# A change to a kernel

A Trainium2 kernel in Tile. Each change is traced through the code before it is run; then its result is given, and at the end why.

## The reference

~~~python
import numpy as np
def setup_inputs():
    batch, n_heads, seq_len, head_dim = 4, 8, 1024, 64
    return {
        "q": np.random.randn(batch, n_heads, seq_len, head_dim).astype(np.float32) * 0.1,
        "k": np.random.randn(batch, n_heads, seq_len, head_dim).astype(np.float32) * 0.1,
        "v": np.random.randn(batch, n_heads, seq_len, head_dim).astype(np.float32) * 0.1,
        "bias": np.random.randn(1, 1, seq_len, seq_len).astype(np.float32) * 0.1,
    }
def reference(q: np.ndarray, k: np.ndarray, v: np.ndarray, bias: np.ndarray) -> np.ndarray:
    head_dim = q.shape[-1]
    scale = 1.0 / np.sqrt(head_dim)
    scores = scale * np.matmul(q, k.transpose(0, 1, 3, 2))
    scores = scores + bias
    scores_max = np.max(scores, axis=-1, keepdims=True)
    attn = np.exp(scores - scores_max) / (np.sum(np.exp(scores - scores_max), axis=-1, keepdims=True) + 1e-8)
    return np.matmul(attn, v).astype(np.float32)
import numpy as _np_drawn
_drawn = setup_inputs
def setup_inputs():
    _np_drawn.random.seed(101306910)
    return _drawn()
~~~

## The kernel

This version passes the check below.

~~~python
from contextlib import ExitStack
import concourse.bass as bass
import concourse.tile as tile
from concourse import mybir
from concourse.masks import make_identity
from concourse._compat import with_exitstack
F32 = mybir.dt.float32
BF = mybir.dt.bfloat16
ACTF = mybir.ActivationFunctionType
ALU = mybir.AluOpType
@with_exitstack
def kernel_body(
    ctx: ExitStack,
    tc: tile.TileContext,
    q: bass.AP,
    k: bass.AP,
    v: bass.AP,
    bias: bass.AP,
    out: bass.AP,
):
    nc = tc.nc
    B, H, S, D = q.shape
    P = 128
    NCH = S // P
    D1 = D + 1
    NP = B * H // 2
    scale = 1.0 / (D ** 0.5)
    HQ = S // 2
    QC = NCH // 2
    qf = q.rearrange("b (g t) (p c) d -> (b g) p t (c d)", t=2, p=P)
    kf = k.rearrange("b (g t) (p c) d -> (b g) p t (c d)", t=2, p=P)
    vf = v.rearrange("b (g t) (p c) d -> (b g) p t c d", t=2, p=P)
    of = out.rearrange("b h (p c) d -> (b h) p c d", p=P)
    bf_ = bias.rearrange("a b (p c) k -> p (a b c) k", p=P)
    consts = ctx.enter_context(tc.tile_pool(name="consts", bufs=1))
    raw = ctx.enter_context(tc.tile_pool(name="raw", bufs=3))
    kvp = ctx.enter_context(tc.tile_pool(name="kvp", bufs=3))
    ep = ctx.enter_context(tc.tile_pool(name="ep", bufs=12))
    op = ctx.enter_context(tc.tile_pool(name="op", bufs=2))
    small = ctx.enter_context(tc.tile_pool(name="small", bufs=4))
    ps_s = ctx.enter_context(tc.tile_pool(name="ps_s", bufs=2, space=bass.MemoryType.PSUM))
    ps_x = ctx.enter_context(tc.tile_pool(name="ps_x", bufs=1, space=bass.MemoryType.PSUM))
    ident = consts.tile([P, P], BF)
    warm = consts.tile([P, 1], F32)
    btraw = consts.tile([P, NCH, S], BF)
    eb = consts.tile([P, 2, NCH, HQ], BF)
    mask = consts.tile([P, 2, S], BF)
    vall = consts.tile([P, 2 * NP, NCH, D1], BF)
    k0f = consts.tile([P, 2, QC, D], F32)
    q0f = consts.tile([P, 2, QC, D], F32)
    zeros = consts.tile([P, HQ], BF)
    raws = {}
    trs = {}
    def load_qk(pr):
        qr = raw.tile([P, 2, NCH, D], BF, name="qr")
        kr = raw.tile([P, 2, NCH, D], BF, name="kr")
        nc.gpsimd.dma_start(out=kr.rearrange("p t c d -> p t (c d)"), in_=kf[pr])
        nc.gpsimd.dma_start(out=qr.rearrange("p t c d -> p t (c d)"), in_=qf[pr])
        raws[pr] = (qr, kr)
    def load_v(pr):
        for t in range(2):
            nc.gpsimd.dma_start(out=vall[:, 2 * pr + t, :, :D], in_=vf[pr, :, t])
    def transpose(pr, which):
        transpose_pe(pr, which)()
    def transpose_pe(pr, which):
        src = raws[pr][which]
        px = ps_x.tile([P, NCH, P], BF, tag="xb" if pr < 2 and which else "xa", name="px")
        for c in range(NCH):
            for t in range(2):
                nc.tensor.transpose(px[t * D:(t + 1) * D, c, :], src[:, t, c, :], ident[:])
        def copy():
            if which == 0:
                dst = kvp.tile([P, 2, NCH * P], BF, name="qT")
                nc.vector.tensor_tensor(
                    dst[:], px.rearrange("p c q -> p (c q)").unsqueeze(1).to_broadcast([P, 2, NCH * P]),
                    mask[:], op=ALU.mult)
            else:
                dst = kvp.tile([P, NCH, P], BF, name="kT")
                nc.vector.tensor_copy(dst[:], px[:])
            trs[(pr, which)] = dst
        return copy
    banks = [(pr, h, qh, kc) for pr in range(NP) for qh in range(2) for kc in range(NCH) for h in range(2)]
    NB = len(banks)
    slots = [list(range(1))] + [list(range(i, min(i + 3, NB))) for i in range(1, NB, 3)]
    NS = len(slots)
    ET = 6
    etiles = {}
    def e_at(b, n):
        b = b + 2
        if b // ET not in etiles:
            etiles[b // ET] = ep.tile([P, ET, HQ], BF, name="E")
        return etiles[b // ET][:, b % ET:b % ET + n, :]
    def s_slot(g):
        ps = ps_s.tile([P, 3, HQ], F32, tag="s", name="ps")
        sl = slots[g]
        n = len(sl)
        for j, b in enumerate(sl):
            pr, h, qh, kc = banks[b]
            qT, kT = trs[(pr, 0)], trs[(pr, 1)]
            nc.tensor.matmul(ps[:, j, :], kT[:, kc, :], qT[:, h, qh * HQ:(qh + 1) * HQ],
                             start=True, stop=True)
        nc.scalar.activation(e_at(sl[0], n), ps[:, :n, :], ACTF.Exp, scale=scale)
    def b_slot(qh, kcs):
        ps = ps_s.tile([P, 3, 2 * HQ], BF, tag="s", name="pb")
        for j, kc in enumerate(kcs):
            for i in range(QC):
                nc.tensor.transpose(ps[:, j, i * P:(i + 1) * P],
                                    btraw[:, qh * QC + i, :].rearrange("p (kp kc) -> p kc kp", kc=NCH)[:, kc, :],
                                    ident[:])
        n = len(kcs)
        nc.scalar.activation(eb[:, qh, kcs[0]:kcs[0] + n, :], ps[:, :n, :HQ], ACTF.Exp)
    def mul_pair(b, n=2):
        pr, h, qh, kc = banks[b]
        e = e_at(b, n)
        nc.vector.tensor_tensor(e, e, eb[:, qh, kc:kc + 1, :].to_broadcast([P, n, HQ]), op=ALU.mult)
    oalls = {}
    po = {}
    def av_bank(b):
        pr, h, qh, kc = banks[b]
        if kc == 0:
            po[h] = ps_x.tile([P, QC, D1], F32, tag="xa" if h == 0 else "xb", name="po")
        acc = po[h]
        e = e_at(b, 1)
        for i in range(QC):
            nc.tensor.matmul(acc[:, i, :], e[:, 0, i * P:(i + 1) * P], vall[:, 2 * pr + h, kc, :],
                             start=(kc == 0 and i == 0), stop=(kc == NCH - 1), skip_group_check=True)
        if kc < NCH - 1:
            return None
        def evac():
            if qh == 0:
                oalls[h] = op.tile([P, NCH, D], F32, tag=f"o{h}", name="oall")
            oall = oalls[h]
            rs = small.tile([P, QC, 1], F32, name="rs")
            nc.vector.reciprocal(rs[:], acc[:, :, D:D1])
            nc.vector.tensor_tensor(oall[:, qh * QC:(qh + 1) * QC, :], acc[:, :, :D],
                                    rs[:].to_broadcast([P, QC, D]), op=ALU.mult)
            if qh == 1:
                nc.sync.dma_start(out=of[2 * pr + h], in_=oall[:])
        return evac
    av_order = []
    for u in range(0, NB, 16):
        av_order += [u + 2 * i for i in range(8)] + [u + 2 * i + 1 for i in range(8)]
    with tc.manual_schedule():
        nc.sync.dma_start(out=k0f.rearrange("p t c d -> p t (c d)"), in_=kf[0][:, :, :QC * D])
        nc.scalar.dma_start(out=q0f.rearrange("p t c d -> p t (c d)"), in_=qf[0][:, :, :QC * D])
        nc.vector.memset(warm[:], 0.0)
        nc.vector.memset(zeros[:], 0.0)
        nc.scalar.activation(warm[:], warm[:], ACTF.Exp)
        make_identity(nc, ident[:])
        qr0 = raw.tile([P, 2, NCH, D], BF, name="qr")
        kr0 = raw.tile([P, 2, NCH, D], BF, name="kr")
        raws[0] = (qr0, kr0)
        nc.gpsimd.dma_start(out=kr0[:, :, QC:, :].rearrange("p t c d -> p t (c d)"), in_=kf[0][:, :, QC * D:])
        nc.gpsimd.dma_start(out=qr0[:, :, QC:, :].rearrange("p t c d -> p t (c d)"), in_=qf[0][:, :, QC * D:])
        nc.gpsimd.dma_start(out=btraw[:, :QC, :], in_=bf_[:, :QC, :])
        for t in range(2):
            for u in range(2):
                nc.vector.memset(mask[t * D:(t + 1) * D, u, :], 1.0 if t == u else 0.0)
        nc.vector.memset(vall[:, :, :, D:D1], 1.0)
        load_v(0)
        load_qk(1)
        nc.gpsimd.dma_start(out=btraw[:, QC:, :], in_=bf_[:, QC:, :])
        load_v(1)
        load_qk(2)
        wm = ps_s.tile([P, 3, HQ], F32, tag="s", name="wm")
        for i in range(8):
            nc.tensor.matmul(wm[:, i % 3, :], zeros[:, :P], zeros[:], start=True, stop=True)
        nc.scalar.copy(kr0[:, :, :QC, :], k0f[:])
        nc.vector.tensor_copy(qr0[:, :, :QC, :], q0f[:])
        kT0 = kvp.tile([P, NCH, P], BF, name="kT")
        qT0 = kvp.tile([P, 2, NCH * P], BF, name="qT")
        trs[(0, 0)], trs[(0, 1)] = qT0, kT0
        def first(half):
            cs = slice(half * QC, (half + 1) * QC)
            pk = ps_x.tile([P, QC, P], BF, tag="xb", name="pk")
            pq = ps_x.tile([P, QC, P], BF, tag="xa", name="pq")
            for px, which in ((pk, 1), (pq, 0)):
                for c in range(QC):
                    for t in range(2):
                        nc.tensor.transpose(px[t * D:(t + 1) * D, c, :], raws[0][which][:, t, half * QC + c, :], ident[:])
            if half == 0:
                nc.scalar.copy(kT0[:, cs, :], pk[:])
            else:
                nc.vector.tensor_copy(kT0[:, cs, :], pk[:])
            qs = slice(half * HQ, (half + 1) * HQ)
            nc.vector.tensor_tensor(qT0[:, :, qs],
                                    pq.rearrange("p c q -> p (c q)").unsqueeze(1).to_broadcast([P, 2, HQ]),
                                    mask[:, :, qs], op=ALU.mult)
        first(0)
        s_slot(0)
        order = [("S", g) for g in range(1, NS)]
        halves = [(0, 1, 2), (3, 4, 5), (6, 7)]
        for at, x in ((5, (0, halves[0])), (7, (0, halves[1])), (9, (0, halves[2])),
                      (11, (1, halves[0])), (13, (1, halves[1])), (15, (1, halves[2]))):
            order.insert(at, ("B",) + x)
        mul_done = {}
        eb_have = set()
        mul_next = 0
        exp_b = 1
        av_next = 0
        pend_t = []
        for pr in range(2, NP):
            pend_t += [(pr, 0, (pr - 2) * 32 + 8), (pr, 1, (pr - 2) * 32 + 24)]
        LAG = 3
        def muls(n):
            nonlocal mul_next
            while n and mul_next < NB:
                pr, h, qh, kc = banks[mul_next]
                w = 2
                if mul_next + w > exp_b or (qh, kc) not in eb_have:
                    break
                mul_pair(mul_next, w)
                for b in range(mul_next, mul_next + w):
                    mul_done[b] = step
                mul_next += w
                n -= 1
        t_wait = None
        for step, item in enumerate(order):
            if item[0] == "S":
                g = item[1]
                s_slot(g)
                new_b = slots[g][-1] + 1
            else:
                b_slot(item[1], item[2])
                new_b = exp_b
            late = []
            if step == 1:
                first(1)
            if step == 8:
                transpose(1, 1)
                transpose(1, 0)
                load_qk(3)
            quota = 4 if (exp_b - av_next) > 18 else 3
            if t_wait is not None and step >= t_wait:
                pr, which, _ = pend_t.pop(0)
                late.append(transpose_pe(pr, which))
                t_wait = None
                quota = 1
                if which == 1:
                    if pr + 2 < NP:
                        load_qk(pr + 2)
                    load_v(pr)
            while quota and av_next < NB:
                b = av_order[av_next]
                if mul_done.get(b, 10 ** 9) > step - LAG:
                    break
                e = av_bank(b)
                if e:
                    late.append(e)
                av_next += 1
                quota -= 1
                if pend_t and av_next == pend_t[0][2]:
                    t_wait = step + 2
            muls(1)
            for f in late:
                f()
            muls(2)
            exp_b = new_b
            if item[0] == "B":
                for kc in item[2]:
                    eb_have.add((item[1], kc))
        while av_next < NB:
            muls(1)
            b = av_order[av_next]
            while mul_next <= b:
                muls(1)
            e = av_bank(b)
            if e:
                e()
            av_next += 1
_INS = ['q', 'k', 'v', 'bias']
_OUTS = [((4, 8, 1024, 64), 'float32')]
def kernel(**inputs):
    import numpy as _np
    import concourse.bacc as _bacc
    import concourse.tile as _tile
    from concourse import mybir as _mybir
    from concourse.bass_utils import run_bass_kernel_spmd as _run
    nc = _bacc.Bacc("TRN2", target_bir_lowering=False, num_devices=1)
    arrays, args = {}, []
    for name in _INS:
        a = _np.ascontiguousarray(inputs[name])
        if a.dtype.kind in "iu":
            a = a.astype(_np.int64)
        arrays[f"in_{name}_dram"] = a
        args.append(nc.dram_tensor(f"in_{name}_dram", a.shape, _mybir.dt.from_np(a.dtype), kind="ExternalInput").ap())
    for i, (shape, dtype) in enumerate(_OUTS):
        dt = _mybir.dt.from_np(_np.dtype(dtype))
        args.append(nc.dram_tensor(f"out_{i}_dram", shape, dt, kind="ExternalOutput").ap())
    with _tile.TileContext(nc) as tc:
        kernel_body(tc, *args)
    r = _run(nc, [arrays], core_ids=[0])
    got = tuple(r.results[0][f"out_{i}_dram"] for i in range(len(_OUTS)))
    return got[0]
~~~

## The check

Each version is built for the chip and then run in the instruction-level simulator with its race detector on. The run must end, and the outputs must be finite and agree with the reference within bounds. A version can fail by a data race, a semaphore race, a deadlock, NaN or inf, wrong values, a read of memory that it has not written, or a refusal by the build. The simulator fills memory that was never written with NaN and refuses most reads of bytes that still belong to an earlier tile. Tile gives a tile its slot at its first write; tiles of one tag take their slots in the order in which the code first writes them, while other ready work may be reordered; a deadlock over slots is found when the kernel is built. The race detector takes semaphore waits and drains, with what follows from them, as order. Queue order serves between TensorE's matmuls and transposes, except in the row-tile case below; on another engine it does not order a compute instruction's write after an earlier compute instruction's read, whatever the distance. It also counts as data races, when nothing orders them, two engines on one PSUM bank and 32-partition quadrant, reads included; two matmuls from different row tiles of one tiling mode into one bank and quadrant; and two Pool instructions in which different Q7 cores both read or both write the same 16 partitions, the cores being counted from each operand's start partition. A wait on an engine's compute instruction covers its earlier compute instructions. Most reads of SBUF or PSUM bytes last written under another tensor's name are refused, padding included.

## Change 1, to the kernel above

~~~diff
--- before.py
+++ after.py
@@ -44,10 +44,10 @@
     warm = consts.tile([P, 1], F32)
     btraw = consts.tile([P, NCH, S], BF)
     eb = consts.tile([P, 2, NCH, HQ], BF)
-    mask = consts.tile([P, 2, S], BF)
+    mask = consts.tile([P, 2, HQ], BF)
     vall = consts.tile([P, 2 * NP, NCH, D1], BF)
     k0f = consts.tile([P, 2, QC, D], F32)
-    q0f = consts.tile([P, 2, QC, D], F32)
+    q0f = [consts.tile([P, QC, D], F32, name=f"q0f{t}") for t in range(2)]
     zeros = consts.tile([P, HQ], BF)
     raws = {}
     trs = {}
@@ -60,33 +60,31 @@
     def load_v(pr):
         for t in range(2):
             nc.gpsimd.dma_start(out=vall[:, 2 * pr + t, :, :D], in_=vf[pr, :, t])
-    def transpose(pr, which):
-        transpose_pe(pr, which)()
-    def transpose_pe(pr, which):
+    def transpose_pe(pr, which, half, tag):
         src = raws[pr][which]
-        px = ps_x.tile([P, NCH, P], BF, tag="xb" if pr < 2 and which else "xa", name="px")
-        for c in range(NCH):
+        px = ps_x.tile([P, QC, P], BF, tag=tag, name="px")
+        for c in range(QC):
             for t in range(2):
-                nc.tensor.transpose(px[t * D:(t + 1) * D, c, :], src[:, t, c, :], ident[:])
+                nc.tensor.transpose(px[t * D:(t + 1) * D, c, :], src[:, t, half * QC + c, :], ident[:])
+        if (pr, which) not in trs:
+            trs[(pr, which)] = (kvp.tile([P, NCH, P], BF, name="kT") if which else
+                                kvp.tile([P, 2, NCH * P], BF, name="qT"))
+        dst = trs[(pr, which)]
         def copy():
             if which == 0:
-                dst = kvp.tile([P, 2, NCH * P], BF, name="qT")
-                nc.vector.tensor_tensor(
-                    dst[:], px.rearrange("p c q -> p (c q)").unsqueeze(1).to_broadcast([P, 2, NCH * P]),
-                    mask[:], op=ALU.mult)
+                nc.vector.tensor_tensor(dst[:, :, half * HQ:(half + 1) * HQ],
+                                        px.rearrange("p c q -> p (c q)").unsqueeze(1).to_broadcast([P, 2, HQ]),
+                                        mask[:], op=ALU.mult)
             else:
-                dst = kvp.tile([P, NCH, P], BF, name="kT")
-                nc.vector.tensor_copy(dst[:], px[:])
-            trs[(pr, which)] = dst
+                nc.vector.tensor_copy(dst[:, half * QC:(half + 1) * QC, :], px[:])
         return copy
     banks = [(pr, h, qh, kc) for pr in range(NP) for qh in range(2) for kc in range(NCH) for h in range(2)]
     NB = len(banks)
-    slots = [list(range(1))] + [list(range(i, min(i + 3, NB))) for i in range(1, NB, 3)]
+    slots = [[0], [1, 2]] + [list(range(i, min(i + 3, NB))) for i in range(3, NB, 3)]
     NS = len(slots)
     ET = 6
     etiles = {}
     def e_at(b, n):
-        b = b + 2
         if b // ET not in etiles:
             etiles[b // ET] = ep.tile([P, ET, HQ], BF, name="E")
         return etiles[b // ET][:, b % ET:b % ET + n, :]
@@ -100,15 +98,14 @@
             nc.tensor.matmul(ps[:, j, :], kT[:, kc, :], qT[:, h, qh * HQ:(qh + 1) * HQ],
                              start=True, stop=True)
         nc.scalar.activation(e_at(sl[0], n), ps[:, :n, :], ACTF.Exp, scale=scale)
-    def b_slot(qh, kcs):
-        ps = ps_s.tile([P, 3, 2 * HQ], BF, tag="s", name="pb")
-        for j, kc in enumerate(kcs):
+    def b_slot(qh, k0):
+        ps = ps_s.tile([P, 3, 2 * HQ], BF, tag="s", name="pb").rearrange("p b (j q) -> p (b j) q", j=2)
+        for j in range(4):
             for i in range(QC):
                 nc.tensor.transpose(ps[:, j, i * P:(i + 1) * P],
-                                    btraw[:, qh * QC + i, :].rearrange("p (kp kc) -> p kc kp", kc=NCH)[:, kc, :],
+                                    btraw[:, qh * QC + i, :].rearrange("p (kp kc) -> p kc kp", kc=NCH)[:, k0 + j, :],
                                     ident[:])
-        n = len(kcs)
-        nc.scalar.activation(eb[:, qh, kcs[0]:kcs[0] + n, :], ps[:, :n, :HQ], ACTF.Exp)
+        nc.scalar.activation(eb[:, qh, k0:k0 + 4, :], ps[:, :4, :], ACTF.Exp)
     def mul_pair(b, n=2):
         pr, h, qh, kc = banks[b]
         e = e_at(b, n)
@@ -141,8 +138,10 @@
     for u in range(0, NB, 16):
         av_order += [u + 2 * i for i in range(8)] + [u + 2 * i + 1 for i in range(8)]
     with tc.manual_schedule():
-        nc.sync.dma_start(out=k0f.rearrange("p t c d -> p t (c d)"), in_=kf[0][:, :, :QC * D])
-        nc.scalar.dma_start(out=q0f.rearrange("p t c d -> p t (c d)"), in_=qf[0][:, :, :QC * D])
+        nc.sync.dma_start(out=k0f[:, :, :2].rearrange("p t c d -> p t (c d)"), in_=kf[0][:, :, :2 * D])
+        nc.scalar.dma_start(out=q0f[0].rearrange("p c d -> p (c d)"), in_=qf[0][:, 0, :QC * D])
+        nc.sync.dma_start(out=q0f[1].rearrange("p c d -> p (c d)"), in_=qf[0][:, 1, :QC * D])
+        nc.sync.dma_start(out=k0f[:, :, 2:].rearrange("p t c d -> p t (c d)"), in_=kf[0][:, :, 2 * D:QC * D])
         nc.vector.memset(warm[:], 0.0)
         nc.vector.memset(zeros[:], 0.0)
         nc.scalar.activation(warm[:], warm[:], ACTF.Exp)
@@ -150,13 +149,16 @@
         qr0 = raw.tile([P, 2, NCH, D], BF, name="qr")
         kr0 = raw.tile([P, 2, NCH, D], BF, name="kr")
         raws[0] = (qr0, kr0)
+        kT0 = kvp.tile([P, NCH, P], BF, name="kT")
+        qT0 = kvp.tile([P, 2, NCH * P], BF, name="qT")
+        trs[(0, 0)], trs[(0, 1)] = qT0, kT0
         nc.gpsimd.dma_start(out=kr0[:, :, QC:, :].rearrange("p t c d -> p t (c d)"), in_=kf[0][:, :, QC * D:])
         nc.gpsimd.dma_start(out=qr0[:, :, QC:, :].rearrange("p t c d -> p t (c d)"), in_=qf[0][:, :, QC * D:])
         nc.gpsimd.dma_start(out=btraw[:, :QC, :], in_=bf_[:, :QC, :])
         for t in range(2):
+            nc.vector.memset(qT0[t * D:(t + 1) * D, 1 - t, :HQ], 0.0)
             for u in range(2):
                 nc.vector.memset(mask[t * D:(t + 1) * D, u, :], 1.0 if t == u else 0.0)
-        nc.vector.memset(vall[:, :, :, D:D1], 1.0)
         load_v(0)
         load_qk(1)
         nc.gpsimd.dma_start(out=btraw[:, QC:, :], in_=bf_[:, QC:, :])
@@ -165,42 +167,41 @@
         wm = ps_s.tile([P, 3, HQ], F32, tag="s", name="wm")
         for i in range(8):
             nc.tensor.matmul(wm[:, i % 3, :], zeros[:, :P], zeros[:], start=True, stop=True)
-        nc.scalar.copy(kr0[:, :, :QC, :], k0f[:])
-        nc.vector.tensor_copy(qr0[:, :, :QC, :], q0f[:])
-        kT0 = kvp.tile([P, NCH, P], BF, name="kT")
-        qT0 = kvp.tile([P, 2, NCH * P], BF, name="qT")
-        trs[(0, 0)], trs[(0, 1)] = qT0, kT0
-        def first(half):
-            cs = slice(half * QC, (half + 1) * QC)
-            pk = ps_x.tile([P, QC, P], BF, tag="xb", name="pk")
-            pq = ps_x.tile([P, QC, P], BF, tag="xa", name="pq")
-            for px, which in ((pk, 1), (pq, 0)):
-                for c in range(QC):
-                    for t in range(2):
-                        nc.tensor.transpose(px[t * D:(t + 1) * D, c, :], raws[0][which][:, t, half * QC + c, :], ident[:])
-            if half == 0:
-                nc.scalar.copy(kT0[:, cs, :], pk[:])
-            else:
-                nc.vector.tensor_copy(kT0[:, cs, :], pk[:])
-            qs = slice(half * HQ, (half + 1) * HQ)
-            nc.vector.tensor_tensor(qT0[:, :, qs],
-                                    pq.rearrange("p c q -> p (c q)").unsqueeze(1).to_broadcast([P, 2, HQ]),
-                                    mask[:, :, qs], op=ALU.mult)
-        first(0)
+        def k_first(c0, cast, copy):
+            cs = slice(c0, c0 + 2)
+            cast(kr0[:, :, cs, :], k0f[:, :, cs, :])
+            px = ps_x.tile([P, 2, P], BF, tag="xb", name="px")
+            for c in range(2):
+                for t in range(2):
+                    nc.tensor.transpose(px[t * D:(t + 1) * D, c, :], kr0[:, t, c0 + c, :], ident[:])
+            copy(kT0[:, cs, :], px[:])
+        def q_first(t, copy):
+            nc.vector.tensor_copy(qr0[:, t, :QC, :], q0f[t][:])
+            px = ps_x.tile([P, QC, P], BF, tag="xa", name="px")
+            for c in range(QC):
+                nc.tensor.transpose(px[t * D:(t + 1) * D, c, :], qr0[:, t, c, :], ident[:])
+            copy(qT0[t * D:(t + 1) * D, t, :HQ], px[t * D:(t + 1) * D, :, :].rearrange("p c q -> p (c q)"))
+        k_first(0, nc.scalar.copy, nc.scalar.copy)
+        q_first(0, nc.vector.tensor_copy)
         s_slot(0)
-        order = [("S", g) for g in range(1, NS)]
-        halves = [(0, 1, 2), (3, 4, 5), (6, 7)]
-        for at, x in ((5, (0, halves[0])), (7, (0, halves[1])), (9, (0, halves[2])),
-                      (11, (1, halves[0])), (13, (1, halves[1])), (15, (1, halves[2]))):
+        q_first(1, nc.vector.tensor_copy)
+        s_slot(1)
+        k_first(2, nc.vector.tensor_copy, nc.vector.tensor_copy)
+        nc.vector.memset(vall[:, :, :, D:D1], 1.0)
+        order = [("S", g) for g in range(2, NS)]
+        for at, x in ((5, (0, 0)), (7, (0, 4)), (11, (1, 0)), (13, (1, 4))):
             order.insert(at, ("B",) + x)
+        early = {1: [(0, 1, 1, "xb")], 3: [(0, 0, 1, "xa")], 6: [(1, 1, 0, "xb")], 7: [(1, 0, 0, "xa")],
+                 8: [(1, 1, 1, "xb")], 9: [(1, 0, 1, "xa")]}
         mul_done = {}
         eb_have = set()
         mul_next = 0
-        exp_b = 1
+        exp_b = 3
         av_next = 0
         pend_t = []
         for pr in range(2, NP):
-            pend_t += [(pr, 0, (pr - 2) * 32 + 8), (pr, 1, (pr - 2) * 32 + 24)]
+            at = (pr - 2) * 32
+            pend_t += [(pr, 0, 0, at + 8), (pr, 1, 0, at + 16), (pr, 1, 1, at + 24), (pr, 0, 1, at + 32)]
         LAG = 3
         def muls(n):
             nonlocal mul_next
@@ -214,6 +215,7 @@
                     mul_done[b] = step
                 mul_next += w
                 n -= 1
+        t_free = [0, 0]
         t_wait = None
         for step, item in enumerate(order):
             if item[0] == "S":
@@ -224,41 +226,44 @@
                 b_slot(item[1], item[2])
                 new_b = exp_b
             late = []
-            if step == 1:
-                first(1)
-            if step == 8:
-                transpose(1, 1)
-                transpose(1, 0)
+            for piece in early.get(step, []):
+                late.append(transpose_pe(*piece))
+            if step == 10:
                 load_qk(3)
             quota = 4 if (exp_b - av_next) > 18 else 3
             if t_wait is not None and step >= t_wait:
-                pr, which, _ = pend_t.pop(0)
-                late.append(transpose_pe(pr, which))
+                pr, which, half, at = pend_t.pop(0)
+                h = (at // 8 - 1) % 2
+                late.append(transpose_pe(pr, which, half, "xb" if h else "xa"))
                 t_wait = None
-                quota = 1
-                if which == 1:
+                t_free[h] = step + 2
+                quota = 3
+                if which == 0 and half == 1:
                     if pr + 2 < NP:
                         load_qk(pr + 2)
                     load_v(pr)
+            n_av = 0
             while quota and av_next < NB:
                 b = av_order[av_next]
                 if mul_done.get(b, 10 ** 9) > step - LAG:
+                    break
+                if banks[b][3] == 0 and step + (n_av >= 2) < t_free[banks[b][1]]:
                     break
                 e = av_bank(b)
                 if e:
                     late.append(e)
                 av_next += 1
                 quota -= 1
-                if pend_t and av_next == pend_t[0][2]:
-                    t_wait = step + 2
-            muls(1)
+                n_av += 1
+                if pend_t and av_next == pend_t[0][3]:
+                    t_wait = step + 1
             for f in late:
                 f()
-            muls(2)
+            muls(3)
             exp_b = new_b
             if item[0] == "B":
-                for kc in item[2]:
-                    eb_have.add((item[1], kc))
+                for kc in range(4):
+                    eb_have.add((item[1], item[2] + kc))
         while av_next < NB:
             muls(1)
             b = av_order[av_next]
~~~

### Trace

1. The diff, hunk by hunk.
 - `mask` shrinks to `[P, 2, HQ]`, and `q0f` becomes two `[P, QC, D]` tiles with own names.
 - `transpose_pe` handles one half (4 chunks) into a tile of tag `xa` or `xb`. It creates `kT`/`qT` on first use, and the copy stays in a closure.
 - `slots` becomes `[0]`, `[1,2]`, `[3,4,5]`, ...; `e_at` loses its `+ 2`.
 - `b_slot` packs four key chunks into the `s` tile viewed `[P, 6, 512]` BF.
 - The first loads are split: k chunks 0-1, q head 0, q head 1, k chunks 2-3.
 - `qT0` is allocated earlier and two of its blocks get a zero memset. The `vall` ones memset moves down.
 - `first` is replaced by `k_first(c0)` (2 chunks) and `q_first(t)`.
 - `order` starts at slot 2, `early` lists pieces by step, and `exp_b` starts at 3.
 - The loop gets `t_free`, four pieces per later pair, and `muls(3)`.

2. Slots and the E tiles. NB = 16·2·8·2 = 512. Slot 2 holds banks 3-5, slot 3 holds 6-8, and the last holds 510, 511. With ET = 6, starts are 0, 1, 3, 6, 9, so b % 6 is 0, 1, 3, 0, 3 with lengths 1, 2, 3, 3, 3. None crosses a tile end. Multiplications start at an even b with n = 2, so b % 6 is 0, 2 or 4 and both entries fit. The dropped offset is consistent.

3. First loads. `k0f[:, :, :2]` receives `kf[0][:, :, :2 * D]`, which is 128 elements per t on both sides. The second piece is 2D to 4D. Each `q0f[t]` gets 256 elements per partition. The cast in `k_first(0)` reads only chunks 0-1, and `q_first(t)` reads only `q0f[t]`. Every byte has its DMA earlier in the code under the same name.

4. `q_first` and the zero blocks. Does head 0's matmul read all 128 partitions of `qT0[:, 0, :HQ]` after they are written? Partitions 0-63 come from `q_first(0)`. Partitions 64-127 come from `memset(qT0[t * D:(t + 1) * D, 1 - t, :HQ], 0.0)` at t = 1. For head 1, t = 0 zeroes 0-63 and `q_first(1)` fills 64-127, before `s_slot(1)`. The PSUM tile is written only on partitions t·64 to t·64+63, and only those are read. Slots 0 and 1 are covered on the q side.

5. The key side, chunk by chunk. Banks are enumerated `for kc in range(NCH) for h in range(2)`, so for b < 16 kc = b // 2.
 - Slot 0, bank 0: kc 0. Slot 1, banks 1, 2: kc 0, 1. Both are written by `k_first(0, ...)`.
 - `k_first(2, ...)` then writes `kT0[:, 2:4, :]`.
 - `order = [("S", g) for g in range(2, NS)]`. Step 0 is slot 2, banks 3, 4, 5: kc 1, 2, 2. Covered.
 - Step 1 is slot 3, banks 6, 7, 8: kc 3, 3, 4. Bank 8 is (0, 0, 0, 4).

6. Who writes `kT0[:, 4, :]` before step 1's matmul? The only writer of chunks 4-7 is the piece `early[1] = [(0, 1, 1, "xb")]`, through `nc.vector.tensor_copy(dst[:, half * QC:(half + 1) * QC, :], px[:])` with half = 1. The insertions into `order` begin at index 5 and do not move steps 0 or 1. Within step 1 the loop first calls `s_slot(g)`, then appends `transpose_pe(*piece)` to `late`, and runs the copy at `for f in late: f()`. The matmul on `kT[:, 4, :]` is thus written ahead of the copy that fills it. Dependencies follow code order, so the later copy is made to wait for the matmul as a write after a read, never the reverse. Under `tc.manual_schedule()` no line moves the copy forward.

7. Comparison with the earlier count, since the shift of slots matters. There slots were [0], [1,2,3], [4,5,6], [7,8,9] with `order` from g = 1. Step 1 was banks 4-6 (kc up to 3) and `first(1)` ran in full at step 1, so bank 8 at step 2 was fed. The new list reaches bank 8 one step sooner, while the piece stays at step 1 and after the slot. The fault is a real off-by-one.

8. What do those bytes hold? `kT0` is the first `kT` tile in `kvp`, so no earlier tile filled its slot. Chunk 4 (128 bf16 on each of 128 partitions) was never written. Its matmul reads fill values. The zeros in `qT0` do not rescue it, as NaN times zero is NaN.

9. Second half of q. Bank 16 (qh = 1) lies in slot 6 = [15,16,17], index 4 of `order`. The piece `(0, 0, 1, "xa")` is at step 3, copied before step 4. This one is in time. Pair 1's pieces at steps 6-9 precede bank 32 in slot 11, about step 12.

10. `b_slot`. Four chunks of 512 bf16 are 4 KiB, chunks 0-1 in the first bank and 2-3 in the second. No transpose crosses 2 KiB. The exp reads `ps[:, :4, :]`, all written. The output `eb[:, qh, k0:k0 + 4, :]` has the same shape.

11. Tags `xa`/`xb`. At step 9 `px` of tag `xa` is written and `av_bank(0)` may follow before the deferred copy (`mul_done[0]` = 6, LAG 3). The matmul into `po` waits for the copy. Ahead of that copy on VectorE stands only `muls(1)`, which needs no AV result. No cycle forms.

12. Weighing. Step 6's read is certain on every schedule and falls in the second loop step, before anything doubtful later. No race is involved, since the later write is ordered behind the read. The expected failure is the matmul of bank 8 reading never-written `kT0[:, 4, :]`. It may be reported as NaN, but the underlying fault is the unwritten read.

Verdict before the run: it reads memory that it has not written, or goes out of bounds (chance of passing: 3 in 100).

### Result

The version read memory that it had not written, or went out of bounds.

~~~text
RuntimeError: Attempt to read data for sbuf tensor kT_104 (id: 18) accessed memory that's uninitialized
~~~

## Trying a fix

Step 6 found this fault: the uninitialized read of sbuf tensor kT_104 (id: 18, likely kT0) is bank 8's matmul on chunk 4 in loop step 1, before that step's deferred copy. Moving this early entry to step 0 supplies chunks 4-7; step 3's q entry is already timely.

~~~diff
--- before.py
+++ after.py
@@ -192,5 +192,5 @@
         for at, x in ((5, (0, 0)), (7, (0, 4)), (11, (1, 0)), (13, (1, 4))):
             order.insert(at, ("B",) + x)
-        early = {1: [(0, 1, 1, "xb")], 3: [(0, 0, 1, "xa")], 6: [(1, 1, 0, "xb")], 7: [(1, 0, 0, "xa")],
+        early = {0: [(0, 1, 1, "xb")], 3: [(0, 0, 1, "xa")], 6: [(1, 1, 0, "xb")], 7: [(1, 0, 0, "xa")],
                  8: [(1, 1, 1, "xb")], 9: [(1, 0, 1, "xa")]}
         mul_done = {}
~~~

Step 0's late copy now precedes step 1's s_slot, so bank 8 reads written bytes. The piece reuses tag xb after k_first(2)'s copy, and no AV work runs yet, so no slot cycle arises. It needs no extra space. Pair 1's pieces end at step 9, before bank 32 at step 12; later pieces also lead their slots. A hidden fault in the xa/xb handoff or first-use layout remains the main risk. Chance of passing: 90 in 100.

The patched version passed the check.

The run confirms that key 0 is early enough: the patch cures the fault on the simulator (not run on a chip) and keeps the change's regrouping. The piece's transposes now stand before slot 3 in TensorE's queue, so banks 6 and 7, which need only chunk 3, queue behind them.

## Why change 1 failed

The rule, that a read of unwritten memory fails, comes from the stated check; that the copy stays behind the matmul comes from the order of the code. Before the change `first(1)` ran in full at step 1 and bank 8 came at step 2, in slot [7, 8, 9].

A chip would be harmed (not run): the code feeds leftover SBUF bytes through Exp into head 0's sums.

The trace in hindsight. The trace's verdict was right. Step 6 decided it, with step 5 supplying that step 1 runs banks 6, 7, 8 and reaches kc 4. Step 7's comparison recounts correctly, as do steps 9 and 10: bank 16 sits in slot 6 at index 4, and `b_slot` fills two banks of 2 KiB.

One statement is false: step 11 puts `muls(1)` ahead of the deferred copy on VectorE, but the diff deletes the `muls(1)` line before `for f in late:`, so the loop step writes no multiplication before the copy, and `muls(3)` follows it. The conclusion that no cycle forms is unaffected. The result settles step 12's doubt over how the fault would be reported: as an uninitialised read.

The patched version changes only the key of one piece and passes the check. For the simulator that settles the q halves, the `b_slot` packing and the tag sharing at step 9.

To carry over. When a software-pipelined loop is regrouped, list for each step the highest chunk its matmuls read, and compare it with the last chunk whose copy is written before that point. A producer placed in the same step but issued after the consumer is one step late.
